# A change to a kernel

A Trainium2 kernel in raw Bass. Each change is traced through the code before it is run; then its result is given, and at the end why.

## The inputs

From the reference program:

~~~python
D_MODEL = 1024
BATCH = 1
SEQ = 256
DEPTH = 1
DEC_BATCH = 8
DEC_SEQ = 1
PAST_LEN = 2048
PAGE_SIZE = 128
N_MEM = 256
CHUNK = 128
A_GROUPS = 4
A_GROUP_DIM = 128
A_WIDTH = A_GROUPS * A_GROUP_DIM
B_PAIRS = ((128, 1), (512, 4), (2048, 16))
B_HEADS_PER_GROUP = 4
B_HEADS = B_HEADS_PER_GROUP * len(B_PAIRS)
B_HEAD_DIM = 64
B_WIDTH = B_HEADS * B_HEAD_DIM
B_OUT = B_HEADS_PER_GROUP * B_HEAD_DIM
BAND_BLOCK = 128
C_HEADS = 4
C_HEAD_DIM = 128
C_WIDTH = C_HEADS * C_HEAD_DIM
N_BRANCH = 3
REL_BUCKETS = 32
REL_MAX_DIST = 2048
N_EXPERTS = 32
TOP_K = 4
D_FF = D_MODEL
SWIGLU_LIMIT = 7.0
SWIGLU_ALPHA = 1.702
MOE_BLOCK = 128
EPS = 1e-6
NEG_INF = -1e30
IN_SPLITS = (B_WIDTH, 2 * B_WIDTH, 3 * B_WIDTH, 3 * B_WIDTH + A_WIDTH, 3 * B_WIDTH + 2 * A_WIDTH, 3 * B_WIDTH + 2 * A_WIDTH + C_WIDTH)
IN_WIDTH = 3 * B_WIDTH + 2 * A_WIDTH + C_WIDTH + N_BRANCH * D_MODEL
kernel_name = 'hybrid_gmlp_dilated_moe_step'
~~~

The reference program's inputs, by name, type and shape:

~~~text
x_prompt: float32 [1, 256, 1024]
x_sample: float32 [8, 1, 1024]
cache_win0_kv: float32 [1, 8, 128, 2, 4, 64]
cache_win1_kv: float32 [1, 8, 512, 2, 4, 64]
cache_win2_kv: float32 [1, 8, 2048, 2, 4, 64]
cache_mem_kv: float32 [1, 8, 256, 2, 4, 128]
mem_prompt: float32 [1, 256, 1024]
rel_bias: float32 [32, 12]
norm_mix: float32 [1, 1024]
norm_mem: float32 [1, 1024]
w_in: float32 [1, 1024, 6912]
ln_v_g: float32 [1, 512]
ln_v_b: float32 [1, 512]
w_spatial: float32 [1, 4, 128, 128]
b_spatial: float32 [1, 4, 128]
w_mem_kv: float32 [1, 1024, 1024]
w_branch_a: float32 [1, 512, 1024]
w_branch_b: float32 [1, 256, 1024]
w_branch_c: float32 [1, 512, 1024]
w_out: float32 [1, 1024, 1024]
norm_ffn: float32 [1, 1024]
w_router: float32 [1, 1024, 32]
b_router: float32 [1, 32]
w_gate_up: float32 [1, 32, 1024, 2048]
b_gate_up: float32 [1, 32, 2048]
w_down: float32 [1, 32, 1024, 1024]
b_down: float32 [1, 32, 1024]
norm_final: float32 [1024]
~~~

## The kernel

This version passes the check below. Parts that the changes do not touch are left out, as marked.

~~~python
import math
from contextlib import ExitStack
import concourse.bass as bass
import numpy as np
from concourse import mybir
F32 = mybir.dt.float32
BF16 = mybir.dt.bfloat16
I32 = mybir.dt.int32
U32 = mybir.dt.uint32
ALU = mybir.AluOpType
ACT = mybir.ActivationFunctionType
AX = mybir.AxisListType
P = 128
D = 1024
KD = D // P
SEQ = 256
NS = 8
NT = SEQ + NS
TILES = ((0, 128), (128, 128), (256, NS))
PAIRS = ((128, 1), (512, 4), (2048, 16))
NG = len(PAIRS)
HPG = 4
# ... lines 23 to 31 left out
E = 32
# ... lines 33 to 39 left out
SLOTS = 64
# ... lines 41 to 45 left out
HALF = NS // 2
# ... lines 47 to 49 left out
PAIRED = KD // 2
PARTS = 3
# ... lines 52 to 95 left out
def schedule():
# ... lines 97 to 110 left out
    for n in range(len(units) + 2):
# ... lines 112 to 115 left out
        if 1 <= n <= len(units):
            s += [("turn", n - 1, units[n - 1])]
# ... lines 118 to 124 left out
            s += [("svb", VALUE_ROUNDS[n]), ("svc", VALUE_ROUNDS[n])]
        if n in ROUND_TURNS:
            s += [("svbt", ROUND_TURNS[n]), ("svct", ROUND_TURNS[n])]
    for br in "cb":
        for m in range(KD):
            s += [("p", br, m), ("g", br, m)]
            if br == "b" and m < 4:
# ... lines 132 to 138 stand in the diff
LAST_USE = {("kc", 3): 0, ("vc", 1): 1, ("q", 3): 2, ("k", 1): 3, ("k", 5): 4, ("v", 1, 0): 5, ("v", 1, 1): 6, ("qc", 3): 7,
            ("zv", 1): 8, ("zu", 3): 9}
for _n, _br in enumerate("acb"):
    LAST_USE[("g", _br, 3)] = 10 + 3 * _n
    LAST_USE[("p", _br, 7)] = 11 + 3 * _n
    LAST_USE[("g", _br, 7)] = 12 + 3 * _n
# ... lines 145 to 151 stand in the diff
    steps = schedule()
    job = {s: n for n, s in enumerate([s for s in steps if s[0] in ROTATING])}
    last_job = {n: job[s] + 1 for s, n in LAST_USE.items()}
    caches = [I[f"cache_win{g}_kv"] for g in range(NG)]
    with ExitStack() as ctx:
        def sb(name, shape, dt=F32):
            return ctx.enter_context(nc.sbuf_tensor(name, shape, dt))
        def sem(name):
            return ctx.enter_context(nc.semaphore(name))
# ... lines 161 to 181 left out
        q_parts = scratch[0:PARTS * E, 3584:4224].bitcast(BF16)
# ... lines 183 to 186 left out
        merged = sb("merged", [P, KD, NT])
        memT = merged[:, :, 0:NM]
        x1 = sb("x1", [P, 3, D])
# ... lines 190 to 193 left out
        kvt = sb("kvt", [P, 2 * 3 * BW])
# ... lines 195 to 208 left out
        ident, triu, before, flip, valid = (sq[:, 0:P], sq[:, P:2 * P], sq[:, 2 * P:3 * P], sq[:, 3 * P:4 * P],
                                            sq[:, 4 * P:4 * P + 3])
# ... lines 211 to 217 left out
        g_mix, g_mem, g_ffn = vec[:, 0:KD], vec[:, KD:2 * KD], vec[:, 2 * KD:3 * KD]
# ... lines 219 to 246 left out
        wr = sb("wr", [P, KD, E])
        br = sb("br", [P, E])
        flat_qk = qk[:, :, :].rearrange("p a b -> p (a b)")
        xr = flat_qk[:, 0:3 * D].rearrange("p (t c) -> p t c", t=3)
# ... lines 251 to 255 left out
        xparts = kvt[:].bitcast(BF16).rearrange("p (a t c) -> p a t c", a=PARTS, t=3)
# ... lines 257 to 262 left out
        sel_p = bT_all[:, 648:744].bitcast(BF16).rearrange("p (t s) -> p t s", t=3)
# ... lines 264 to 270 left out
        lg = small[:, 0:96].rearrange("p (t e) -> p t e", t=3)
        mx8 = small[:, 96:120].rearrange("p (t e) -> p t e", t=3)
# ... lines 273 to 277 left out
        ex = small[:, 880:976].rearrange("p (t e) -> p t e", t=3)
# ... lines 279 to 288 left out
        psum = ctx.enter_context(nc.psum_tensor("psum", [P, 8 * 512], F32))
        bank = [psum[:, n * 512:(n + 1) * 512] for n in range(4)]
        wide = [psum[:, (4 + 2 * n) * 512:(6 + 2 * n) * 512] for n in range(2)]
        p_h, p_hT, p_y, p_x = psum[:, 0:1024], psum[:, 1024:2048].rearrange("p (k s) -> p k s", k=KD), wide[0][:, 0:512], wide[0][:, 512:1024]
# ... lines 293 to 298 left out
        s_sq, s_vecr, s_wsp, s_rel, s_sels, s_lnw, s_bsp, s_w00 = (sem("in_" + n) for n in (
            "square", "vectors", "wsp", "rel", "sample", "lnw", "bsp", "w00"))
        s_router_in, s_gfin_in, s_brow_in, s_grow_in = sem("in_router"), sem("in_gfin"), sem("in_brow"), sem("in_g_ffn_row")
        s_mem_in = [sem(f"in_mem{t}") for t in range(2)]
        s_x_in, s_xagain = sem("in_x"), sem("in_x_again")
        s_block_in = [sem(f"block_in{n}") for n in range(4)]
        s_chunk_in = [sem(f"chunk_in{n}") for n in range(CHUNKS)]
        s_used = sem("chunks_used")
        s_job = sem("job_done")
        s_taken = [sem(f"taken{n}") for n in range(3)]
        s_done = {n: sem("ready_" + n) for n in (
            "ones", "vec", "wspT", "rel_aug", "hrow", "sbias", "xn", "memn", "memT", "xT", "kcT", "kvc", "q", "k", "v", "ktok", "qc",
            "qs", "vts", "sdiag", "selfb", "sk", "va", "vraw", "uT", "aT", "sexp", "sprob", "parmax", "bs", "cs", "th", "merged",
            "masks", "posm", "bexp", "lgs")}
        s_hstore, s_hank, s_kv_in, s_kv_used, s_out = sem("hankel_stored"), sem("in_hankel"), sem("kv_in"), sem("kv_used"), sem("out")
        s_kvin = [sem(f"kv_in{n}") for n in range(KEYS)]
        s_qzero, s_qhi, s_qrest, s_qmid, s_qlow, s_qspread, s_qspreadc, s_qread = (
            sem("sample_q_" + n) for n in ("zeroed", "high", "rest", "mid", "low", "spread", "spread_c", "read"))
        s_valin = [sem(f"values_in{n}") for n in range(HALF)]
        s_kvout, s_kvcout, s_vaout = sem("out_kv"), sem("out_memkv"), sem("out_chunk_v")
        s_copy = sem("out_shift")
        s_score, s_max, s_exp, s_prob, s_turned, s_pt, s_mixed, s_mixout = (sem("att_" + n) for n in (
            "scores", "max", "exp", "probs", "turned", "probs_t", "mixed", "out"))
        s_ss, s_ms, s_rt, s_rs = sem("sum_squares"), sem("mean_square"), sem("root"), sem("inv_root")
        s_tmax, s_texp = sem("top_shifted"), sem("top_exp")
        s_accout, s_ylast = sem("experts_summed"), sem("last_y_tok")
        s_dve, s_act = sem("dve_step"), sem("act_step")
        s_p, s_pg, s_selb, s_gath, s_xf, s_gu, s_h, s_hturn, s_silu, s_actv, s_ytok, s_gturn, s_gT, s_scat, s_acc, s_y = (
            sem("moe_" + n) for n in ("select", "gated_select", "bias_select", "gathered", "x_rows", "gate_up", "h", "h_turned", "silu",
                                      "act", "y_tok", "g_turned", "gT", "scattered", "added", "y"))
# ... lines 329 to 335 stand in the diff
            eng.wait_ge(s_taken[job[s] % 3], job[s] // 3 + 1)
        block = ctx.enter_context(nc.Block())
        @block.sync
        def _(sp):
            with nc.allow_non_contiguous_dma(reason="small vectors"):
                for t in range(2):
                    sp.dma_start(mem_tok[:, t, :], I["mem_prompt"][0, t * P:(t + 1) * P, :]).then_inc(s_mem_in[t], 16)
                sp.dma_start(x1[:, 0:2, :], I["x_prompt"][0].rearrange("(t p) c -> p t c", p=P)).then_inc(s_x_in, 16)
                sp.dma_start(x1[0:NS, 2, :], I["x_sample"][:, 0, :]).then_inc(s_x_in, 16)
            copies = []
            for b in range(NS):
                copies.append((2, slice(b, b + 1)))
                if b == 3:
                    copies.append((1, slice(0, 4)))
            copies += [(1, slice(4, 8)), (0, slice(0, 8))]
# ... lines 351 to 359 left out
            for n, (name, src) in enumerate(blocks):
# ... lines 361 to 365 left out
                if name == "gc1":
                    sp.wait_ge(s_mixed, 2 * (CH + HPG))
                    sp.dma_start(x1[:, 0:2, :], I["x_prompt"][0].rearrange("(t p) c -> p t c", p=P)).then_inc(s_xagain, 16)
                    sp.dma_start(x1[0:NS, 2, :], I["x_sample"][:, 0, :]).then_inc(s_xagain, 16)
                    sp.wait_ge(s_kvcout, 16)
                    sp.dma_start(brow, I["b_gate_up"][0]).then_inc(s_brow_in, 16)
                    sp.dma_start(g_row, I["norm_ffn"].to_broadcast([P, D])).then_inc(s_grow_in, 16)
# ... lines 373 to 408 left out
            sp.wait_ge(s_done["posm"], 1)
# ... lines 410 to 415 left out
            sp.dma_start(O[0][0, 0:P], x1[:, 0, :]).then_inc(s_out, 16)
            sp.wait_ge(s_fin, 2)
            sp.dma_start(O[0][0, P:2 * P], x1[:, 1, :]).then_inc(s_out, 16)
            sp.wait_ge(s_fin, 3)
            sp.dma_start(O[1][:, 0, :], x1[0:NS, 2, :]).then_inc(s_out, 16)
# ... lines 421 to 423 left out
        def _(pool):
# ... lines 425 to 427 left out
            with nc.allow_non_contiguous_dma(reason="small vectors"):
# ... lines 429 to 432 left out
                pool.dma_start(lnw[:, 0, :], I["ln_v_g"].to_broadcast([P, 512])).then_inc(s_lnw, 16)
                pool.dma_start(lnw[:, 1, :], I["ln_v_b"].to_broadcast([P, 512])).then_inc(s_lnw, 16)
                pool.dma_start(bsp.rearrange("p g i -> p (g i)"),
                              I["b_spatial"].rearrange("d g i -> d (g i)").to_broadcast([P, AG * P])).then_inc(s_bsp, 16)
                pool.dma_start(w00[:], I["w_spatial"][:, :, 0, 0].to_broadcast([P, AG])).then_inc(s_w00, 16)
                pool.dma_start(wr[:], I["w_router"][0].rearrange("(k p) e -> p k e", p=P)).then_inc(s_router_in, 16)
                pool.dma_start(br[:], I["b_router"].to_broadcast([P, E])).then_inc(s_router_in, 16)
# ... lines 440 to 446 left out
            def stream(a, b, rows_b, rows_c, landed):
# ... lines 448 to 451 left out
                for n, rows in enumerate(rows_c):
                    pool.dma_start(rows, src if len(rows_c) == 1 else src[:, n:n + 1, :]).then_inc(landed, 16)
# ... lines 454 to 457 left out
            def values(b):
                if b < 2:
                    pool.wait_ge(s_kv_used, NS - 1 + b)
                elif b == 2:
                    pool.wait_ge(s_vaout, 16)
                    pool.wait_ge(s_job, job[("sp", AG - 1)] + 1)
                    pool.wait_ge(s_done["lgs"], 1)
# ... lines 465 to 477 left out
            for a, rows in ((0, k_tok), (1, v_tok)):
                for g, (w, _) in enumerate(PAIRS):
                    c = slice(g * 256, (g + 1) * 256)
                    first = 0 if w >= SEQ else 1
                    dst = O[2 + g][0, 0, :, a].rearrange("(t p) h c -> p t (h c)", p=P)
                    pool.dma_start(dst, rows[:, first:2, c]).then_inc(s_kvout, 16)
                    pool.dma_start(O[6 + g][0, :, w - 1, a].rearrange("b h c -> b (h c)"), rows[0:NS, 2, c]).then_inc(s_kvout, 16)
# ... lines 485 to 488 left out
            pool.wait_ge(s_done["va"], 1)
            pool.dma_start(O[9][0, :, 0].rearrange("b g c -> b (g c)"), va[0:NS, 2, :]).then_inc(s_vaout, 16)
            pool.wait_ge(s_done["lgs"], 1)
            nc.gpsimd.partition_all_reduce(smax[:], samp[:], P, bass.bass_isa.ReduceOp.max).then_inc(s_done["parmax"], 1)
            for b in range(2, NS):
                values(b)
            pool.wait_ge(s_job, job[("rt",)] + 1)
            nc.gpsimd.memset(y_tok, 0.0).then_inc(s_yzero, 1)
            nc.gpsimd.memset(acc[:], 0.0).then_inc(s_acczero, 1)
# ... lines 498 to 504 left out
        def _(pe):
            def mm(out, lhsT, rhs, start=True, stop=True, **kw):
                return nc.tensor.matmul(out, lhsT, rhs, start=start, stop=stop, **kw)
            def turn(out, in_, n):
                return nc.tensor.transpose(out, in_, ident[0:n, 0:n])
# ... lines 510 to 526 left out
            pe.wait_ge(s_done["ones"], 2)
            for s in steps:
# ... lines 529 to 551 left out
                elif kind == "memT":
                    k, = a
                    pe.wait_ge(s_done["memn"], 1)
                    for t in range(2):
                        last = turn(o[:, t * P:(t + 1) * P], mem_tok[:, t, k * P:(k + 1) * P], P)
                elif kind == "xT":
                    k, = a
                    pe.wait_ge(s_done["xn"], 1)
# ... lines 560 to 603 left out
                elif kind == "selfb":
                    pe.wait_ge(s_done["sdiag"], 1)
                    last = mm(o[:, 0:NS * NH], ones[0:NS, :], sdiag[:].rearrange("p b h -> p (b h)"))
                elif kind == "skb":
# ... lines 608 to 615 left out
                    mm(spread_b[b % 2][:, 512:BW], spread, q_parts[:, 512:BW]).then_inc(s_qspread, 1)
                elif kind == "skc":
# ... lines 618 to 620 left out
                    mm(spread_c, pick_b[:, b:b + 1].to_broadcast([PARTS * E, P]), q_parts[:, BW:BW + 512]).then_inc(s_qspreadc, 1)
# ... lines 622 to 644 left out
                elif kind == "vat":
                    pe.wait_ge(s_done["va"], 1)
# ... lines 647 to 652 left out
                elif kind == "p":
                    br_, m = a
                    if br_ == "a":
                        pe.wait_ge(s_done["aT"], 1 + AG)
# ... lines 657 to 667 left out
                elif kind == "score":
# ... lines 669 to 671 left out
                    if what == "C":
                        mm(wide[0][:, 0:NM], qcT[:, h, t * P:(t + 1) * P], kcT[:, h, :]).then_inc(s_score, 1)
# ... lines 674 to 712 left out
                elif kind == "ssum":
                    pe.wait_ge(s_done["sexp"], 2)
                    last = mm(o[:, 0:NS * (NH + 2 * CH)], ones[:], samp[:])
                elif kind == "svb":
                    r, = a
                    if r == 0:
                        pe.wait_ge(s_done["sprob"], 1)
# ... lines 720 to 722 left out
                    for g in range(NG):
                        for i in range(HALF):
                            last = mm(o[32 * i:32 * i + HPG, 0:HPG * HD], pb[:, r * HALF + i, g, :], v_b[i][:, g, :], g == 0, g == NG - 1)
                elif kind == "svc":
                    r, = a
                    pc = sC.rearrange("p (b t h) -> p b t h", b=NS, t=2)
                    for t in range(2):
                        for i in range(HALF):
                            rows = v_c[i][0][:, t, :] if len(v_c[i]) == 1 else v_c[i][t][:, 0, :]
                            last = mm(o[32 * i:32 * i + CH, 0:CH * CD], pc[:, r * HALF + i, t, :], rows, t == 0, t == 1)
                elif kind in ("svbt", "svct"):
                    r, = a
                    taken(pe, kind[:3], r)
                    c0, cn = (0, 2) if kind == "svbt" else (HPG * HD, CH)
                    rows = 32 * (HALF - 1) + HPG
                    for i in range(cn):
                        last = turn(o[:, i * P:i * P + rows], mixed_s[:, c0 + i * P:c0 + (i + 1) * P], rows)
                elif kind == "wo":
                    t, n = a
                    pe.wait_ge(s_done["merged"], 3 * KD)
# ... lines 743 to 751 stand in the diff
                    n, = a
                    taken(pe, "wos", n)
                    last = mm(o[0:NS, :], sample_sum, sample_part[:, n, :])
# ... lines 755 to 769 stand in the diff
                    taken(pe, "rt")
                    for t, (t0, tn) in enumerate(TILES):
                        last = mm(o[0:tn, t * E:(t + 1) * E], lgT[:, t0:t0 + tn], quarters)
                elif kind == "pos":
                    pe.wait_ge(s_done["masks"], 1)
                    for t in range(3):
                        for u in range(t + 1):
                            mm(o[:, t * E:(t + 1) * E], before_b[:] if u == t else ones_b[:], mskb[:, u, :], u == 0, u == t)
                    for t in range(3):
# ... lines 779 to 794 stand in the diff
                    pe.wait_ge(s_acc, n32 * KD + 2 * (j - 1))
                cs = slice(j * P, (j + 1) * P)
                mm(p_a[j % 2][0], y_upper[:, cs], gT[0:SLOTS, :])
                mm(p_a[j % 2][1], y_lower[:, cs], gT[SLOTS:2 * SLOTS, :]).then_inc(s_scat, 1)
            def turn_gates():
                for t, (t0, tn) in enumerate(TILES):
                    last = turn(p_gT[:, t0:t0 + tn], sel_g[0:tn, t, :], tn)
                last.then_inc(s_gturn, 1)
            def column_pair(out, stationary, left, right, first, final):
                mm(out[0:SLOTS], stationary, left, first, final, skip_group_check=True)
                return mm(out[SLOTS:2 * SLOTS], stationary, right, first, final, skip_group_check=True)
# ... lines 806 to 812 stand in the diff
                    for n in range(len(job) - 3, len(job)):
                        pe.wait_ge(s_taken[n % 3], n // 3 + 1)
                with pe.Fori(0, E) as i:
                    n33 = b * (E + 1) + i
                    n32 = b * E + i
                    for k in range(KD):
                        if k == 0:
# ... lines 820 to 835 left out
                        if k == PAIRED + 1:
                            pe.wait_ge(s_selb, n32 + 1)
                            for n in range(2):
                                column_pair(p_h[:, n * 512:(n + 1) * 512], sel_b[0:PARTS * E, 0:SLOTS], bias[0:PARTS * E, n * 512:(n + 1) * 512],
                                            bias[0:PARTS * E, D + n * 512:D + (n + 1) * 512], False, False)
# ... lines 841 to 844 left out
                    for half in range(2):
                        pe.wait_ge(s_h, n32 * 2 + (half + 1))
                        for k in range(half * PAIRED, (half + 1) * PAIRED):
                            first = k // 4 * 4 * P + k % 4
                            last = turn(p_hT[:, k, :], h_tok[:, first:first + 4 * P - 3:4], P)
                        last.then_inc(s_hturn, 1)
                    gather(n33 + 2)
# ... lines 852 to 865 left out
            with pe.If(flag > SLOTS):
# ... lines 867 to 869 left out
            def turn_sums(t):
                t0, tn = TILES[t]
                for k in range(KD):
                    mm(joined[t][0:tn, k * P:(k + 1) * P], acc[:, k, t0:t0 + tn], ident, k % 4 == 0, False, skip_group_check=True)
            def last_expert(t):
                t0, tn = TILES[t]
                mm(joined[t][0:tn, 0:512], gT[0:SLOTS, t0:t0 + tn], y_upper, False, True, skip_group_check=True)
                mm(joined[t][0:tn, 512:1024], gT[SLOTS:2 * SLOTS, t0:t0 + tn], y_lower, False, True,
# ... lines 878 to 886 stand in the diff
        @block.vector
        def _(dve):
            done = [0]
            def seq(ins):
                done[0] += 1
                ins.then_inc(s_dve, 1)
                dve.wait_ge(s_dve, done[0])
            def rms_scale(r, n, count):
# ... lines 895 to 900 stand in the diff
            rms_scale(stat[:, 0:2], D, 2)
            dve.wait_ge(s_rt, 1)
            seq(V.reciprocal(stat[:, 0:2], stat[:, 0:2]))
            for t in range(2):
                ins = V.tensor_scalar(mem_tok[:, t, :], mem_tok[:, t, :], stat[:, t:t + 1], None, ALU.mult)
                if t == 0:
                    seq(ins)
            ins.then_inc(s_done["memn"], 1)
            for s in steps:
# ... lines 910 to 922 left out
                elif kind == "wsp":
                    ready()
                    V.tensor_tensor(wspT, o.rearrange("p (g i) -> p g i", g=AG),
                                        triu.unsqueeze(1).to_broadcast([P, AG, P]), ALU.mult).then_inc(free, 1)
                    V.tensor_copy(pick_b[:], quarters[0:PARTS * E, 0:NS])
# ... lines 928 to 931 left out
                elif kind == "memT":
                    k, = a
                    ready()
                    V.tensor_scalar(memT[:, k, :], o[:, 0:NM], g_mem[:, k:k + 1], None, ALU.mult).then_inc(free, 1)
                elif kind == "xn":
# ... lines 937 to 943 left out
                    ins.then_inc(s_done["xn"], 1)
                elif kind == "xT":
                    k, = a
                    ready()
                    V.tensor_scalar(hT[:, k, :], o[:, 0:NT], g_mix[:, k:k + 1], None, ALU.mult).then_inc(free, 1)
                elif kind == "q":
                    ready()
                    V.tensor_scalar(qT[:, a[0], :], o[:, 0:NT], B_SCALE, None, ALU.mult).then_inc(free, 1)
# ... lines 952 to 959 left out
                elif kind in ("qs", "qcs"):
# ... lines 961 to 964 left out
                    if kind == "qcs":
# ... lines 966 to 969 left out
                        V.tensor_tensor(sdiag[:], ident[0:NS, 0:NS].unsqueeze(2).to_broadcast([NS, NS, NH]),
                                        slog[:].unsqueeze(1).to_broadcast([NS, NS, NH]), ALU.mult).then_inc(s_done["sdiag"], 1)
                elif kind == "qrest":
                    dve.wait_ge(s_qhi, 1)
                    V.tensor_tensor(qs, qs, q_parts[0:NS, :], ALU.subtract).then_inc(s_qrest, 1)
                elif kind == "qlow":
                    dve.wait_ge(s_qmid, 1)
                    V.tensor_tensor(q_parts[2 * E:2 * E + NS, :], qs, q_mid, ALU.subtract).then_inc(s_qlow, 1)
# ... lines 978 to 985 left out
                elif kind == "sdot":
# ... lines 987 to 989 left out
                    V.tensor_tensor(prod[:, 0:BW], kv_b[b % KEYS].rearrange("p g c -> p (g c)"), spread_b[b % 2], ALU.mult).then_inc(s_qread, 1)
# ... lines 991 to 993 left out
                    V.tensor_tensor(prod.rearrange("p (t c) -> p t c", t=2), kv_c[b % KEYS], spread_c.unsqueeze(1).to_broadcast([P, 2, 512]),
                                    ALU.mult).then_inc(s_qread, 1)
# ... lines 996 to 998 left out
                elif kind == "norm_v":
# ... lines 1000 to 1015 left out
                    dve.sem_inc(s_done["va"], 1)
                elif kind == "vat":
# ... lines 1018 to 1022 left out
                    V.tensor_tensor(t3, o[:, 0:AG * NS].rearrange("p (g b) -> p g b", g=AG),
                                        w00[:].unsqueeze(2).to_broadcast([P, AG, NS]), ALU.mult).then_inc(free, 1)
                    own()
                    seq(V.tensor_tensor(t3, t3, bsp[:, :, 0:1].to_broadcast([P, AG, NS]), ALU.add))
                    V.tensor_tensor(uT[:, :, SEQ:NT], uT[:, :, SEQ:NT], t3, ALU.mult).then_inc(s_done["aT"], 1)
                elif kind == "sp":
# ... lines 1029 to 1031 left out
                    V.tensor_tensor(t2, o[:, 0:SEQ].rearrange("p (t i) -> p t i", t=2),
                                        bsp[:, g, :].unsqueeze(1).to_broadcast([P, 2, P]), ALU.add).then_inc(free, 1)
                    own()
                    seq(V.tensor_tensor(uT[:, g, 0:SEQ], uT[:, g, 0:SEQ], tmp[1][:, 0:SEQ], ALU.mult))
                    dve.sem_inc(s_done["aT"], 1)
                elif kind == "slog":
# ... lines 1038 to 1040 left out
                    dve.sem_inc(s_done["lgs"], 1)
                elif kind == "stop":
                    dve.wait_ge(s_done["parmax"], 1)
# ... lines 1044 to 1057 left out
                    dve.sem_inc(s_done["lgs"], 1)
                elif kind == "ssum":
# ... lines 1060 to 1074 left out
                    dve.sem_inc(s_done["sprob"], 1)
# ... lines 1076 to 1095 left out
                elif kind == "score":
# ... lines 1097 to 1099 left out
                    if what == "C":
                        seq(V.tensor_reduce(m, wide[0][:, 0:NM], AX.X, ALU.max))
                        V.tensor_scalar(m, m, -C_SCALE, None, ALU.mult).then_inc(s_max, 1)
                    else:
# ... lines 1104 to 1106 left out
                        V.tensor_scalar(m, m, -1.0, None, ALU.mult).then_inc(s_max, 1)
# ... lines 1108 to 1114 left out
                    V.tensor_scalar(pv, pv, r, None, ALU.mult).then_inc(s_prob, 1)
# ... lines 1116 to 1124 left out
                elif kind == "g":
# ... lines 1126 to 1130 left out
                    V.scalar_tensor_tensor(tmp[i % 2], th[i % 2][:], 1.0, o[:, 0:NT], ALU.add, ALU.mult).then_inc(s_taken[n % 3], 1)
                    dve.wait_ge(s_taken[n % 3], n // 3 + 1)
                    if br_ == "a":
                        if m == 0:
                            taken(dve, "kct", 1)
                        V.tensor_scalar(merged[:, m, :], tmp[i % 2], 0.5, None, ALU.mult).then_inc(s_done["merged"], 1)
                    else:
                        seq(V.scalar_tensor_tensor(merged[:, m, :], tmp[i % 2], 0.5, merged[:, m, :], ALU.mult, ALU.add))
                        dve.sem_inc(s_done["merged"], 1)
                elif kind in ("wo", "woz"):
                    t, n2 = a if kind == "wo" else (2, a[0])
                    tn = TILES[t][1]
                    cs = slice(n2 * 512, (n2 + 1) * 512)
# ... lines 1144 to 1146 left out
                    V.tensor_tensor(x1[0:tn, t, cs], x1[0:tn, t, cs], o[0:tn, :], ALU.add).then_inc(free, 1)
                    own()
                    V.tensor_tensor(xr[0:tn, t, cs], x1[0:tn, t, cs], g_row[0:tn, cs], ALU.mult).then_inc(s_xq, 1)
                elif kind == "xt":
                    t, n2 = a
                    t0, tn = TILES[t]
                    if n2 == 0:
                        ready()
                        ks = slice(0, KD if t == 2 else 4)
                        V.tensor_copy(rowsT[:, ks, t0:t0 + tn], o[:, 0:ks.stop * tn].rearrange("p (k t) -> p k t", t=tn)).then_inc(free, 1)
                elif kind == "scale":
                    g, = a
                    cs = slice(24, 26) if g == 0 else slice(26, 27)
                    dve.wait_ge(s_ss, (9, 11)[g])
                    seq(V.tensor_tensor(stat[:, cs], stat[:, cs.start + 8:cs.stop + 8], stat[:, cs.start + 11:cs.stop + 11], ALU.add))
                    V.tensor_scalar(stat[:, cs], stat[:, cs], 1.0 / D, EPS, ALU.mult, ALU.add).then_inc(s_ms, 1)
                    dve.wait_ge(s_rt, 4 + g)
                    V.reciprocal(stat[:, cs], stat[:, cs]).then_inc(s_scale, 1)
                elif kind == "rest":
                    t, = a
                    tn = TILES[t][1]
                    dve.wait_ge(s_xhi, NORMED[t] + 1)
                    dve.wait_ge(s_job, job[("xt", t, 0 if t == 2 else 1)] + 1)
# ... lines 1170 to 1180 stand in the diff
                        dve.wait_ge(s_kvout, 16 * 12)
                        V.memset(xparts[0:PARTS * E, 0, 2, :], 0.0)
                        V.memset(small[:, 0:880], 0.0)
                        V.memset(lowest[0:SLOTS, :], -3.4028234663852886e38)
# ... lines 1185 to 1190 stand in the diff
                    elif part == 3:
                        dve.wait_ge(s_bmid, 2)
                        V.tensor_tensor(bias[2 * E:3 * E, 0:2 * D], brow, flat_qk.bitcast(BF16)[0:E, 0:2 * D], ALU.subtract).then_inc(s_bias, 1)
                elif kind == "lg":
                    ready()
                    dve.wait_ge(s_router_in, 32)
                    dve.wait_ge(s_scale, 2)
                    for t, (_, tn) in enumerate(TILES):
                        ins = V.scalar_tensor_tensor(lg[0:tn, t, :], o[0:tn, t * E:(t + 1) * E], stat[0:tn, 24 + NORMED[t]:25 + NORMED[t]],
                                                     br[0:tn, :], ALU.mult, ALU.add)
                        if t < 2:
                            seq(ins)
                    ins.then_inc(free, 1)
                    own()
                elif kind == "top":
# ... lines 1206 to 1212 stand in the diff
                                        idf[:, :, 0:TOPK].unsqueeze(2).to_broadcast([P, 3, E, TOPK]), ALU.is_equal))
# ... lines 1214 to 1219 stand in the diff
                    for n in range(1, PARTS):
                        seq(V.tensor_copy(posm[n * E:n * E + NS, 2, :], posm[0:NS, 2, :]))
            def count_over():
                n = job[("pos",)]
                seq(V.tensor_reduce(most, bank[n % 3][0:1, 3 * E:4 * E], AX.X, ALU.max))
                V.tensor_copy(over[:], most).then_inc(s_taken[n % 3], 1)
                dve.wait_ge(s_taken[n % 3], n // 3 + 1)
                dve.sem_inc(s_done["posm"], 1)
            def gate_weights():
                dve.wait_ge(s_texp, 1)
                seq(V.tensor_tensor(gw, ex, msk, ALU.mult))
                seq(V.tensor_reduce(gsum, gw, AX.X, ALU.add))
                seq(V.reciprocal(gsum, gsum))
                seq(V.tensor_tensor(gw, gw, gsum.unsqueeze(2).to_broadcast([P, 3, E]), ALU.mult))
                seq(V.tensor_scalar(gws[:], gw, 1.0 / ALPHA, None, ALU.mult))
# ... lines 1235 to 1237 left out
                V.tensor_copy(gate_slots[:, :, :, 0, :], gw.unsqueeze(2).to_broadcast([P, 3, 2, E])).then_inc(s_pg, 1)
            def select_p(b, e):
                first = iota[:, b * SLOTS:(b + 1) * SLOTS] if isinstance(b, int) else iota[:, bass.ds(b * SLOTS, SLOTS)]
                place = posm[:, :, e:e + 1] if isinstance(e, int) else posm[:, :, bass.ds(e, 1)]
                V.tensor_tensor(sel_p, first.unsqueeze(1).to_broadcast([P, 3, SLOTS]), place.to_broadcast([P, 3, SLOTS]),
                                ALU.is_equal).then_inc(s_p, 1)
            def add_up(n32, j):
                dve.wait_ge(s_scat, n32 * PAIRED + (j + 1))
                for c, part in ((j, 0), (PAIRED + j, 1)):
                    V.tensor_tensor(acc[:, c, :], p_a[j % 2][part], acc[:, c, :], ALU.add).then_inc(s_acc, 1)
            def one_pass(b):
                if not isinstance(b, int):
# ... lines 1250 to 1255 stand in the diff
                with dve.Fori(0, E) as i:
                    n33 = b * (E + 1) + i
                    n32 = b * E + i
                    dve.wait_ge(s_p, n33 + 1)
                    dve.wait_ge(s_gturn, n32 + 1)
                    V.tensor_tensor(sel_g.rearrange("p t (a s) -> p t a s", a=2), sel_p.unsqueeze(2).to_broadcast([P, 3, 2, SLOTS]),
                                    gws[:, :, bass.ds(i, 1)].unsqueeze(3).to_broadcast([P, 3, 2, SLOTS]), ALU.mult).then_inc(s_pg, 1)
                    V.tensor_copy(sel_b[0:PARTS * E, 0:SLOTS],
                                  expert_row[:, bass.ds(i, 1)].to_broadcast([PARTS * E, SLOTS])).then_inc(s_selb, 1)
# ... lines 1265 to 1269 left out
                    for half in range(2):
                        hs = slice(half * 512, (half + 1) * 512)
                        dve.wait_ge(s_gu, n32 * 2 + (half + 1))
                        V.tensor_scalar(h_tok[:, hs], p_h[:, hs], LIMIT, lowest[:, 0:1], ALU.min, ALU.max).then_inc(s_h, 1)
                    for half in range(2):
                        ks = slice(half * PAIRED, (half + 1) * PAIRED)
                        dve.wait_ge(s_silu, n32 * 2 + (half + 1))
                        V.scalar_tensor_tensor(actT[:, ks, :], p_hT[:, ks, SLOTS:2 * SLOTS], 1.0, silu[:, ks, :], ALU.add,
                                               ALU.mult).then_inc(s_actv, 1)
# ... lines 1279 to 1281 left out
            with dve.If(flag > SLOTS):
# ... lines 1283 to 1292 left out
            def finish(t):
# ... lines 1294 to 1296 left out
                V.scalar_tensor_tensor(x1[0:tn, t, :], x1[0:tn, t, :], stat[0:tn, 28 + t:29 + t], gfin[0:tn, :], ALU.mult,
                                       ALU.mult).then_inc(s_fin, 1)
# ... lines 1299 to 1309 left out
        def _(act):
# ... lines 1311 to 1334 left out
            for s in steps:
# ... lines 1336 to 1393 left out
                elif kind == "stop":
                    act.wait_ge(s_done["lgs"], 2)
                    A.activation(samp[:], samp[:], ACT.Exp).then_inc(s_done["sexp"], 1)
                    A.activation(sself[:], sself[:], ACT.Exp).then_inc(s_done["sexp"], 1)
# ... lines 1398 to 1418 left out
                elif kind == "g":
# ... lines 1420 to 1422 left out
                    if i >= 2:
                        act.wait_ge(s_done["merged"], i - 1)
# ... lines 1425 to 1446 left out
                elif kind == "hi":
# ... lines 1448 to 1450 left out
                    act.wait_ge(s_xq, 4 if t != 1 else 6)
                    A.activation(xparts[0:tn, 0, t, :], xr[0:tn, t, :], ACT.Copy, scale=stat[0:tn, 24 + NORMED[t]:25 + NORMED[t]]).then_inc(s_xhi, 1)
                elif kind == "rest":
                    t, = a
                    tn = TILES[t][1]
                    act.wait_ge(s_xrest, NORMED[t] + 1)
                    if t == 2:
                        A.copy(xparts[E:E + NS, 0, 2, :], xr[0:NS, 2, :])
                    A.copy(xparts[0:tn, 1, t, :], xr[0:tn, t, :]).then_inc(s_xmid, 1)
# ... lines 1460 to 1462 left out
                elif kind == "bias":
                    part, = a
# ... lines 1465 to 1474 left out
                elif kind == "top":
                    act.wait_ge(s_tmax, 1)
                    A.activation(ex, ex, ACT.Exp).then_inc(s_texp, 1)
                    act.dma_start(gfin, I["norm_final"].rearrange("(a d) -> a d", a=1).to_broadcast([P, D])).then_inc(s_gfin_in, 16)
            def take_x(n33):
                act.wait_ge(s_gath, n33 + 1)
                A.copy(xg, p_x.rearrange("p (k s) -> p k s", k=KD)).then_inc(s_xf, 1)
# ... lines 1482 to 1484 left out
            def one_pass(b):
# ... lines 1486 to 1490 left out
                with act.Fori(0, E) as i:
# ... lines 1492 to 1494 left out
                    for half in range(2):
                        ks = slice(half * PAIRED, (half + 1) * PAIRED)
                        act.wait_ge(s_hturn, n32 * 2 + (half + 1))
                        A.activation(silu[:, ks, :], p_hT[:, ks, 0:SLOTS], ACT.Silu, scale=ALPHA).then_inc(s_silu, 1)
# ... lines 1499 to 1543 left out
~~~

## The check

Each version is built for the chip and then run in the instruction-level simulator with its race detector on. The run must end, and the outputs must be finite and agree with the reference within bounds. A version can fail by a data race, a semaphore race, a deadlock, NaN or inf, wrong values, a read of memory that it has not written, or a refusal by the build. The simulator fills memory that was never written with NaN and refuses most reads of bytes that still belong to an earlier tile.

## Change 1, to the kernel above

~~~diff
--- before.py
+++ after.py
@@ -132,7 +132,7 @@
                 s += [("bias", m)]
     s += [("wos", 0), ("wos", 1), ("wo", 0, 0), ("woz", 0), ("wo", 0, 1), ("woz", 1), ("scale", 0), ("hi", 2), ("hi", 0)]
     s += [("wo", 1, 0), ("xt", 2, 0), ("xt", 0, 0), ("rest", 2), ("wo", 1, 1), ("xt", 0, 1), ("xt", 1, 0), ("scale", 1), ("xt", 1, 1)]
-    s += [("rest", 0), ("hi", 1), ("lo", 2), ("rt",), ("rest", 1), ("lg",), ("top",), ("lo", 0), ("lo", 1), ("pos",)]
+    s += [("rest", 0), ("hi", 1), ("lo", 2), ("lo", 0), ("rt",), ("rest", 1), ("lg",), ("top",), ("pos",)]
     return s
 ROTATING = {"vec", "wsp", "rel", "sbias", "memT", "kc", "xT", "vc", "kct", "q", "k", "v", "vs", "vsz", "kt", "qc", "qs", "qcs", "vts",
             "selfb", "zv", "zvs", "zvz", "zu", "vat", "sp", "p", "g", "ssum", "svb", "svc", "svbt", "svct", "wos", "wo", "woz", "xt", "rt", "lg", "pos"}
@@ -145,7 +145,6 @@
 LAST_USE[("wo", 1, 0)] = 19
 LAST_USE[("wo", 1, 1)] = 20
 NORMED = {2: 0, 0: 1, 1: 2}
-ROWS_DONE = {("wo", 0, 0): 1, ("woz", 0): 2, ("wo", 0, 1): 3, ("woz", 1): 4, ("wo", 1, 0): 5, ("wo", 1, 1): 6}
 def build(nc, I, C, O):
     blocks = mixer_blocks(*(I[n] for n in ("w_in", "w_mem_kv", "w_branch_a", "w_branch_b", "w_branch_c", "w_out")))
     block_at = {name: n for n, (name, _) in enumerate(blocks)}
@@ -329,7 +328,7 @@
         s_yzero, s_bdown = sem("y_tok_zeroed"), sem("in_b_down")
         s_bhi, s_bmid, s_bias, s_bres = (sem("bias_" + n) for n in ("high", "mid", "done", "rest"))
         s_xq, s_scale, s_xhi, s_xrest, s_xmid, s_xlo = (sem("rows_" + n) for n in ("gained", "scale", "high", "rest", "mid", "low"))
-        s_acczero = sem("acc_zeroed")
+        s_acczero, s_router = sem("acc_zeroed"), sem("router_gained")
         s_iota = sem("iota")
         s_finj, s_fin, s_finT = sem("final_joined"), sem("final_rows"), sem("final_added")
         def taken(eng, *s):
@@ -743,9 +742,9 @@
                     last = row_tile(o, merged, weights(f"o{n}"), t, 512)
                 elif kind == "wos":
                     n, = a
-                    pe.wait_ge(s_done["merged"], 3 * KD)
                     w = weights(f"o{n}")
                     for k in range(KD):
+                        pe.wait_ge(s_done["merged"], 2 * KD + k + 1)
                         r = slice(k % 4 * E, (k % 4 + 1) * E)
                         last = mm(o[r, :], merged[:, k, NT - E:NT], w[:, k, :], k < 4, k >= 4)
                 elif kind == "woz":
@@ -755,15 +754,19 @@
                 elif kind == "xt":
                     t, n = a
                     t0, tn = TILES[t]
-                    pe.wait_ge(s_xq, ROWS_DONE[("woz", 1) if t == 2 else ("wo", t, n)])
+                    for x in ((("woz", 0), ("woz", 1)) if t == 2 else (("wo", t, n),)):
+                        taken(pe, *x)
                     ks = range(KD) if t == 2 else range(4 * n, 4 * n + 4)
                     for i, k in enumerate(ks):
-                        last = turn(o[:, i * tn:(i + 1) * tn], xr[0:tn, t, k * P:(k + 1) * P], tn)
+                        last = turn(o[:, i * tn:(i + 1) * tn], x1[0:tn, t, k * P:(k + 1) * P], tn)
                 elif kind == "rt":
-                    pe.wait_ge(s_router_in, 32)
-                    for x in (("xt", 2, 0), ("xt", 0, 0), ("xt", 0, 1), ("xt", 1, 0), ("xt", 1, 1)):
+                    pe.wait_ge(s_router, 1)
+                    for x in (("xt", 2, 0), ("xt", 0, 0), ("xt", 1, 0)):
                         taken(pe, *x)
                     for k in range(KD):
+                        if k == 4:
+                            taken(pe, "xt", 0, 1)
+                            taken(pe, "xt", 1, 1)
                         r = slice(k % 4 * E, (k % 4 + 1) * E)
                         last = mm(o[r, 0:NT], wr[:, k, :], rowsT[:, k, :], k < 4, k >= 4)
                 elif kind == "lg":
@@ -779,16 +782,18 @@
                         last = mm(o[0:1, 3 * E:4 * E], ones_b[:, 0:1], mskb[:, t, :], t == 0, t == 2)
                 if kind in ROTATING:
                     last.then_inc(s_job, 1)
-            pe.wait_ge(s_xlo, 3)
-            def gather(count):
+            def gather(count, part=None):
                 pe.wait_ge(s_p, count)
-                for k in range(KD):
-                    first = k // 2 * 2 * P + k % 2
-                    ks, out = slice(first, first + 2 * P - 1, 2), p_x[:, k * SLOTS:(k + 1) * SLOTS]
-                    for t in range(2):
-                        for n in range(PARTS):
-                            mm(out, xparts[:, n, t, ks], sel_p[:, t, :], t + n == 0, False)
-                    last = mm(out, xparts[0:PARTS * E, 0, 2, ks], sel_p[0:PARTS * E, 2, :], False, True)
+                last_part = (1, PARTS - 1)
+                for t, n in [(0, n) for n in range(PARTS)] + [(2, 0)] + [(1, n) for n in range(PARTS)]:
+                    if part:
+                        pe.wait_ge(s_xlo, part(t, n))
+                    for k in range(KD):
+                        first = k // 2 * 2 * P + k % 2
+                        ks, out = slice(first, first + 2 * P - 1, 2), p_x[:, k * SLOTS:(k + 1) * SLOTS]
+                        rows = PARTS * E if t == 2 else P
+                        last = mm(out, xparts[0:rows, n, t, ks], sel_p[0:rows, t, :], (t, n, k) == (0, 0, 0), (t, n) == last_part,
+                                  skip_group_check=True)
                 last.then_inc(s_gath, 1)
             def scatter(n32, j):
                 if j >= 2:
@@ -806,7 +811,7 @@
             def one_pass(b):
                 if not isinstance(b, int):
                     pe.wait_ge(s_xf, b * (E + 1))
-                gather(b * (E + 1) + 1)
+                gather(b * (E + 1) + 1, (lambda t, n: 3 if (t, n) == (1, PARTS - 1) else 2) if isinstance(b, int) else None)
                 if isinstance(b, int):
                     pe.wait_ge(s_pg, 1)
                     turn_gates()
@@ -878,9 +883,9 @@
                    skip_group_check=True).then_inc(s_finj, 1)
             pe.wait_ge(s_accout, 1)
             turn_sums(0)
-            turn_sums(1)
             pe.wait_ge(s_ylast, 1)
             last_expert(0)
+            turn_sums(1)
             last_expert(1)
             turn_sums(2)
             last_expert(2)
@@ -895,6 +900,11 @@
                 dve.wait_ge(s_ss, count)
                 nc.vector.tensor_scalar(r, r, 1.0 / n, EPS, ALU.mult, ALU.add).then_inc(s_ms, 1)
             V = nc.vector
+            def low_part(t):
+                tn = TILES[t][1]
+                dve.wait_ge(s_xmid, NORMED[t] + 1)
+                low = xparts[2 * E:2 * E + NS, 0, 2, :] if t == 2 else xparts[:, 2, t, :]
+                V.tensor_tensor(low, xr[0:tn, t, :], xparts[0:tn, 1, t, :], ALU.subtract).then_inc(s_xlo, 1)
             V.memset(ones[:], 1.0).then_inc(s_done["ones"], 1)
             seq(V.memset(stat[:], 1.0))
             V.memset(rel[REL_BUCKETS:REL_BUCKETS + 1, :], 1.0).then_inc(s_done["ones"], 1)
@@ -1170,11 +1180,7 @@
                     V.scalar_tensor_tensor(xr[0:tn, t, :], xr[0:tn, t, :], stat[0:tn, 24 + NORMED[t]:25 + NORMED[t]], xparts[0:tn, 0, t, :],
                                            ALU.mult, ALU.subtract).then_inc(s_xrest, 1)
                 elif kind == "lo":
-                    t, = a
-                    tn = TILES[t][1]
-                    dve.wait_ge(s_xmid, NORMED[t] + 1)
-                    low = xparts[2 * E:2 * E + NS, 0, 2, :] if t == 2 else xparts[:, 2, t, :]
-                    V.tensor_tensor(low, xr[0:tn, t, :], xparts[0:tn, 1, t, :], ALU.subtract).then_inc(s_xlo, 1)
+                    low_part(*a)
                 elif kind == "bias":
                     part, = a
                     if part == 0:
@@ -1185,6 +1191,8 @@
                         V.memset(lowest[SLOTS:2 * SLOTS, :], -LIMIT)
                         V.tensor_copy(before_b[:], before)
                         V.tensor_copy(ones_b[:], ones[:])
+                        dve.wait_ge(s_router_in, 32)
+                        V.tensor_tensor(wr[:], wr[:], g_ffn.unsqueeze(2).to_broadcast([P, KD, E]), ALU.mult).then_inc(s_router, 1)
                     elif part == 1:
                         dve.wait_ge(s_bhi, 1)
                         V.tensor_tensor(brow, brow, bias[0:E, 0:2 * D], ALU.subtract).then_inc(s_bres, 1)
@@ -1206,7 +1214,6 @@
                     for t in range(3):
                         seq(V.max(mx8[:, t, :], lg[:, t, :]))
                         seq(V.max_index(idx[:, t, :], mx8[:, t, :], lg[:, t, :]))
-                    V.tensor_tensor(ex, lg, mx8[:, :, 0:1].to_broadcast([P, 3, E]), ALU.subtract).then_inc(s_tmax, 1)
                     seq(V.tensor_scalar(idf, idx[:], 1.0, None, ALU.add))
                     dve.wait_ge(s_iota, 1)
                     seq(V.tensor_tensor(eq, iota[:, 0:E].unsqueeze(1).unsqueeze(3).to_broadcast([P, 3, E, TOPK]),
@@ -1214,6 +1221,7 @@
                     seq(V.tensor_reduce(msk, eq, AX.X, ALU.add))
                     seq(V.tensor_tensor(mskb[:], msk, valid.unsqueeze(2).to_broadcast([P, 3, E]), ALU.mult))
                     dve.sem_inc(s_done["masks"], 1)
+                    V.tensor_tensor(ex, lg, mx8[:, :, 0:1].to_broadcast([P, 3, E]), ALU.subtract).then_inc(s_tmax, 1)
                 elif kind == "pos":
                     ready()
                     seq(V.scalar_tensor_tensor(posm[:, :, 0:E], o[:, 0:3 * E].rearrange("p (t e) -> p t e", t=3), 1.0, mskb[:], ALU.add, ALU.mult))
@@ -1250,6 +1258,7 @@
                     dve.wait_ge(s_gath, b * (E + 1))
                 select_p(b, 0)
                 if isinstance(b, int):
+                    low_part(1)
                     gate_weights()
                     count_over()
                     dve.wait_ge(s_acczero, 1)
~~~

### Trace

1. Hunks in order.
 - `schedule`: `("lo", 0)` moves ahead of `("rt",)`; `("lo", 1)` leaves the schedule.
 - `ROWS_DONE` is deleted. Semaphore `s_router` is added.
 - `wos`: one `merged` wait becomes one per k.
 - `xt`: waits `taken` on x1's writers and transposes `x1` instead of `xr`.
 - `rt`: waits `s_router`; the `(xt,0,1)` and `(xt,1,1)` waits move to k == 4.
 - PE: `s_xlo >= 3` is deleted; `gather` runs t,n outer and k inner, with `part` waits in the static pass.
 - PE tail: `turn_sums(1)` moves behind `last_expert(0)`.
 - DVE: `low_part` helper; `wr` is multiplied by `g_ffn` in bias part 0; the `s_tmax` subtract moves behind the masks; `low_part(1)` follows `select_p(0, 0)`.

2. `wos`. Branches run a, c, b, so `s_done["merged"]` is 16 before branch b. For k=0 the wait is 17, for k=3 it is 20, for k=7 it is 24 = 3*KD. Each branch-b `g` finishes `merged[:, m, :]` by `seq` and then does `sem_inc`. Value 16+k+1 therefore means slice k is final. The matmuls of k and k+4 share a quadrant as before. DVE's branch-b `g` steps need only PE jobs that precede `wos`, so no cycle arises.

3. `xt`. Is x1 complete when PE transposes it? `V.tensor_tensor(x1..., o...).then_inc(free, 1)` carries the `taken` count. For t=2 both `woz` halves are awaited, covering k=0..7. For t=0, n=1 the columns 512..1023 are those of `("wo", 0, 1)`. x1 and xr are both F32 and the identity is F32. A later `wo` of the same row tile writes the other 512 columns. The new read is ordered.

4. Router arithmetic. Earlier the rows were x1*g_row and wr was plain. Now x1 is plain and wr[p,k,e] is scaled by g_ffn[p,k], the same product when `vec` holds norm_ffn in that third. The lines that fill `vec` are left out. The operands are [P, KD, E], with `unsqueeze(2)` broadcasting 8 columns over 32. `dve.wait_ge(s_router_in, 32)` needs both Pool DMAs in full. PE's `pe.wait_ge(s_router, 1)` follows the product, so the removed PE wait is subsumed. `lg` still waits 32 for `br`.

5. `rt`. k=0..3 read rowsT[:, 0:4, :], written from `xt` (2,0), (0,0) and (1,0). k=4..7 also need (0,1) and (1,1), awaited at k == 4. The t=2 copy covers all KD. Nothing is missing there.

6. `lo` order on DVE. `low_part(2)` waits `s_xmid >= 1` and `low_part(0)` waits 2. ACT's `rest` 0 produces the second count; it needs `s_xrest >= 2`, which DVE's `rest` 0 gave earlier. Neither needs `rt`, so the move does not block. After these, s_xlo is 2. `low_part(1)` in `one_pass` waits `s_xmid >= 3` and brings s_xlo to 3.

7. PSUM flags in the new `gather`. p_x is 512 fp32, one bank, with eight 64-column outputs. The start flag is now only at (t,n,k) = (0,0,0). The Trainium skill's PSUM page says that flag clears the written bits of the whole 2 KiB bank over the quadrants written, and later matmuls without it overwrite where the bit is clear. So k=1..7 at (0,0) overwrite and later parts add. With k now inner, this single start is the consistent choice. The sample part uses 96 rows on both operands, as before.

8. Are all operands of the first gather ready? The order is (0,0), (0,1), (0,2), (2,0), (1,0), (1,1), (1,2). `part` gives 2 for the first six and 3 for the last.
 - t=0: `low_part(0)` waited `s_xmid >= 2`, so its high and middle parts precede s_xlo = 2. Covered.
 - t=2: the middle copy by ACT precedes s_xmid = 1, and the low part gives s_xlo = 1. Covered.
 - (1,0): xparts[:,0,1,:] is written by ACT `hi` 1, which raises s_xhi to 3. DVE `rest` 1 waits `s_xhi, NORMED[1] + 1` = 3 and precedes `select_p(0, 0)`, whose s_p = 1 PE awaits. Covered through DVE.
 - (1,1): xparts[:,1,1,:] is written by ACT `A.copy(xparts[0:tn, 1, t, :], xr[0:tn, t, :]).then_inc(s_xmid, 1)` at `rest` 1, the third s_xmid count. PE waits only s_xlo >= 2, which needs s_xmid >= 2.

9. Could another chain put that third s_xmid before (1,1)? DVE between `rest` 1 and `select_p` runs `lg` (job, router_in, scale 2), `top` (iota) and `pos` (job). None waits on ACT after its `rest` 1. `s_texp` follows it on ACT, but DVE waits that in `gate_weights`, after `select_p` and `low_part(1)`. PE's `lg` waits `taken(pe, "rt")`; the engine that copies lgT is in left-out lines, but `("rt",)` stands before `("rest", 1)` in the schedule, so even an ACT copy there gives no order. The `pos` branch on PE waits only DVE's masks. `s_pg` and the `s_taken` loop come after the gather. The deleted `pe.wait_ge(s_xlo, 3)` had carried this dependency, since the low part of t=1 waits s_xmid = 3.

10. Does the (1,2) wait at 3 help? It comes after the eight (1,1) matmuls on the same in-order stream, so it is too late for them. ACT may still be writing xparts[:,1,1,:] while PE reads it. The long top-k chain on DVE probably makes the copy land first in time, but no semaphore states it.

11. Remaining places. The moved `s_tmax` subtract still reads lg and mx8 after their `seq` waits; ACT's `top` awaits it, and no DVE wait on ACT lies between. At the tail, `turn_sums(1)` and `last_expert(1)` keep their order with a start flag per bank; the `joined` definitions are left out. Dynamic passes use part None, when s_xlo already reached 3 in pass 0.

12. Weighing: the arithmetic, start flags and deadlock questions close on printed lines. The unordered pair, ACT's middle-part copy of tile 1 against PE's (1,1) gather matmuls, remains on every schedule as a missing edge. The values would likely be right by timing, so the race detector should be the first to object.

Verdict before the run: it fails with a data race (chance of passing: 15 in 100).

### Result

The version failed with a data race.

~~~text
RaceCondition: Single-core race (core 0)
READ(kvt) without proper synchronization with prior op WRITE(kvt) which is Activation instruction #134, but this READ is only synchronized with Activation instructions through #133.
Prior Instruction I-3659 : ACT TensorCopy wait:S[rows_rest]>=3 out=[dt.bfloat16@kvt_set+4096:[[9216, 128], [1, 1024]]] in=[dt.float32@qk_set+1024:[[3168, 128], [1, 1024]]]  update:S[rows_mid]++1
Current Instruction I-1847 :  PE Matmult wait:S[rows_low]>=2 out=[dt.float32@psum_set+2560:[[4096, 128], [1, 64]]] in=[dt.bfloat16@bT_set+1360:[[2112, 128], [1, 64]], dt.bfloat16@kvt_set+4096:[[9216, 128], [2, 128]]] start_tensor_calc=False stop_tensor_calc=False tile_size=(128, 128) tile_position=(0, 0) 
~~~

## Trying a fix

Step 8 found it: `rows_mid` is `s_xmid`, ACT #134 its third copy, and the PE read at `kvt_set+4096` is part (1,1), waiting only `rows_low` (`s_xlo`) for 2. It needs 3, which `low_part(1)` raises after `s_xmid >= 3`; the `part` lambda must give that.

~~~diff
--- before.py
+++ after.py
@@ -812,5 +812,5 @@
                 if not isinstance(b, int):
                     pe.wait_ge(s_xf, b * (E + 1))
-                gather(b * (E + 1) + 1, (lambda t, n: 3 if (t, n) == (1, PARTS - 1) else 2) if isinstance(b, int) else None)
+                gather(b * (E + 1) + 1, (lambda t, n: 3 if t == 1 and n > 0 else 2) if isinstance(b, int) else None)
                 if isinstance(b, int):
                     pe.wait_ge(s_pg, 1)
~~~

With 3 required from (1,1) on, the ACT copy precedes the read through DVE, while t=0, the sample part and (1,0) still need only 2. `low_part(1)` waits for nothing of this gather, so no cycle arises, and no count or allocation changes. The risk left is a second fault that this race hid, in the moved softmax subtract, the scaled router or the tail, likely where left-out aliases matter. Chance of passing: 88 in 100.

The patched version passed the check.

The run confirms that the named race is gone and that no second fault showed in the simulator; the patched version was not run on a chip. The patch cures the race but orders more than needed. "It needs 3" is too strong: `s_xmid >= 3` would suffice for (1,1). The eight (1,1) matmuls lose their overlap with the `low_part(1)` subtract. The moved hunks were only run together.

## Why change 1 failed

`gather` used to run after `pe.wait_ge(s_xlo, 3)`, and that one wait also covered ACT's middle part of tile 1.

The rule comes from the Trainium skill's architecture overview: engines are independent and order only through semaphores, and unsynchronised access to the same memory is a real hazard. In the failing version a chip has no order here either.

The trace in hindsight. The forecast before the first run was right. Steps 8 and 9 decided it, and both hold. The recount agrees: in the failing version six of the seven parts wait for 2 and one for 3, and in the patched version five wait for 2 and two for 3. The `merged` waits are 17, 20 and 24 for k = 0, 3 and 7.

The patched version keeps the `x1` transposes, the `g_ffn` product in `wr`, the single start flag, the split `rt` waits and the tail order. Its pass settles those doubts for the simulator, for all of them together. Step 4 rested on left-out lines that fill `vec`, and the tail claim in step 11 on the unseen `joined`. Step 9 did not rest on the unseen `lgT` copy, since it showed that even an ACT copy there would stand before `rest` 1. Step 10's claim that the copy lands first is a timing guess.

To carry over. When one late wait is split into per-part waits, list for each part which engine writes it and check that the new semaphore value, or another wait the reader has already passed, implies that write: part (1,0) is covered by `s_p`, not by `s_xlo`. A count raised by the last stage of one tile does not by itself order the middle stage of the next tile.
